# A change to a kernel

A Trainium2 kernel in raw Bass. Each change is traced through the code before it is run; then its result is given, and at the end why.

## The inputs

From the reference program:

~~~python
D_MODEL = 1024
BATCH = 1
SEQ = 256
DEPTH = 1
MIX_WIDTH = D_MODEL
PLE_DIM = 256
DA_WIDTH = MIX_WIDTH // 2
DA_HEADS = 4
DA_V_DIM = DA_WIDTH // DA_HEADS
DA_HEAD_DIM = DA_V_DIM // 2
ROT_DIM = DA_HEAD_DIM // 4
ROPE_THETA = 500000.0
Q_BLOCK = 128
HG_WIDTH = MIX_WIDTH - DA_WIDTH
HG_HEADS = 4
HG_KEY_DIM = HG_WIDTH // HG_HEADS
HG_VAL_DIM = HG_WIDTH // HG_HEADS
CHUNK = 64
D_FF = 2816
CONV_WIDTH = 3
EPS = 1e-6
IN_SPLIT_SIZES = (
    DA_HEADS * 2 * DA_HEAD_DIM,
    DA_HEADS * 2 * DA_HEAD_DIM,
    DA_HEADS * DA_V_DIM,
    HG_HEADS * HG_KEY_DIM,
    HG_HEADS * HG_KEY_DIM,
    HG_HEADS * HG_KEY_DIM,
    HG_HEADS * HG_VAL_DIM,
    HG_HEADS * HG_VAL_DIM,
)
IN_COLS = sum(IN_SPLIT_SIZES)
IN_SPLIT_POINTS = tuple(int(c) for c in np.cumsum(IN_SPLIT_SIZES)[:-1])
HEAD_DIM = 64
FOX_HEADS = 8
DSA_HEADS = 8
IDX_HEADS = 8
IDX_DIM = 32
TOPK_MAX = 256
ROPE_FRACTION = 4
N_SUBLAYERS = 3
NORM_EPS = 1e-6
FOX_WIDTH = FOX_HEADS * HEAD_DIM
def setup_inputs(seed=0):
    out = dict(first_inputs(seed))
    for name, value in second_inputs(seed + 1).items():
        if name != "x":
            out[name + "_2"] = value
    return out
def setup_inputs(seed=0):
    import zlib
    import numpy as np
    out = dict(_drawn_inputs(seed))
    spreads = {}
    factors = {'lam_q1': 8.0,
     'lam_k2': 2.871,
     'hg_lb_gamma': 3.599,
     'hg_norm_g': 2.838,
     'ffn_conv_b': 5.91,
     'norm_ple_g': 7.328,
     'ada_b_2': 3.561,
     'norm_g_2': 4.03,
     'fox_f_bias_2': 64.0,
     'fox_qk_g_2': 8.0,
     'dsa_qk_g_2': 8.0}
    for name, (base, spread) in spreads.items():
        noise = np.random.default_rng([zlib.crc32(name.encode()), seed]).standard_normal(out[name].shape)
        drawn = base * np.exp(spread * noise) if base else spread * noise
        out[name] = jnp.asarray(drawn.astype(out[name].dtype))
    for name, factor in factors.items():
        out[name] = (out[name] * factor).astype(out[name].dtype)
    return out
~~~

## The kernel

This version passes the check below. Parts that the changes do not touch are left out, as marked.

~~~python
from contextlib import ExitStack
import numpy as np
import concourse.bass as bass
from concourse import mybir
ALU = mybir.AluOpType
ACT = mybir.ActivationFunctionType
F32 = mybir.dt.float32
F32R = mybir.dt.float32r
I32 = mybir.dt.int32
BF16 = mybir.dt.bfloat16
AXX = mybir.AxisListType.X
P = 128
S = 256
TT = S // P
D = 1024
KT = D // P
FF = 2816
FSTEP = FF // 256
ADA_UNITS = FSTEP
ADA_TAIL = (9 * D - 256 * FSTEP - 512 * FSTEP) // 256
MOD_AT = [0, 2 * FSTEP, 6 * FSTEP, 9 * KT]
# ... lines 22 to 29 left out
IN1, OUT1, FFN1, PLE, PGATE = 0, 16, 20, 53, 54
# ... lines 31 to 49 left out
LEVEL_AT = [6, 7, 8, 9, 10, 11, 12, 13]
# ... lines 51 to 92 left out
def two_blocks(nc, A, out):
    with ExitStack() as ctx:
# ... lines 95 to 99 left out
        def sem(name):
            if name not in sems:
                sems[name] = ctx.enter_context(nc.semaphore(name))
            return sems[name]
# ... lines 104 to 107 left out
        xT = sb("xT", [KT, S])
        hh = sb("hh", [KT, S], F32R)
        hl = sb("hl", [KT, S], F32R)
# ... lines 111 to 126 left out
        rstd = sb("rstd", [S])
        nb = sb("nb", [KT, S])
# ... lines 129 to 150 left out
        psW = psX[:, 0:3, :]
# ... lines 152 to 248 left out
        def _(sp):
# ... lines 250 to 256 left out
            def rows2(b, w, r0):
                rows = slice(r0, r0 + 256) if isinstance(r0, int) else bass.ds(r0, 256)
                return [(kview(raw[b % 3], 2), w[rows, :].rearrange("(k p) n -> p k n", p=P))]
            def coldyn(b, w, c0):
                if isinstance(c0, int):
# ... lines 262 to 309 left out
            def ada(u, tile, r=0, cols=256, k0=0, ks=KT):
                if not (isinstance(u, int) and u == 0):
                    sp.wait_ge(sem(f"ada{r}_used"), u)
                c0 = P * tile
                c = slice(c0, c0 + cols) if isinstance(c0, int) else bass.ds(c0, cols)
# ... lines 315 to 319 left out
            def ada_tail(v):
                ada(2 * FSTEP + v, MOD_AT[2] + 2 * v)
            def ffn(b, w1, w3, w2, piece, peel):
# ... lines 323 to 327 left out
                if peel > 1:
                    sp.wait_ge(sem("x_ready"), X_OUT2 + 1)
                    piece(0, 2)
                def step(i, more=True):
                    for n, chunk in enumerate((coldyn(b + 2, w1, 256 * i + 256), coldyn(b + 3, w3, 256 * i + 256),
                                               rows2(b + 4, w2, 256 * i))):
                        load(b + 2 + n, chunk, i)
                        if more:
                            piece(i, n)
                step(0, False)
                for i in range(1, peel):
                    step(i)
                with sp.Fori(peel, FSTEP - 2) as i:
                    step(i, peel == 1)
                step(FSTEP - 2, peel == 1)
                load(b + 32, rows2(b + 32, w2, 256 * (FSTEP - 1)))
# ... lines 344 to 354 left out
            for j in range(4):
                load(PGATE + j, cols(PGATE + j, A["w_ple_gate"][0], 256 * j))
                if j == 0:
                    ada_unit(FSTEP - 1)
# ... lines 359 to 362 left out
            for j, (what, c0) in enumerate(IN2_COLS):
# ... lines 364 to 368 left out
                if j < 2:
                    ada_group(FSTEP - 1, j)
# ... lines 371 to 375 left out
            ffn(FFN3, *(A[f"ffn2_{w}_2"][0] for w in ("w1", "w3", "w2")), tail, ADA_TAIL)
# ... lines 377 to 391 left out
        def _(act):
            a_ = nc.scalar
            def hi(b, i=0):
                if isinstance(i, int) and b + 3 * i >= CHUNKS:
                    return
                assert b != HI_POOL
                act.wait_ge(sem(f"raw{b % 3}"), raw_count(b, i))
                if b >= RING:
                    act.wait_ge(sem("wt_used"), b - 2 + 3 * i)
                a_.copy(whi[b % 3][:, :], raw[b % 3][:, :]).then_inc(sem("hi_ready"), 1)
            def squares(m, ks, need):
                for k in ks:
                    act.wait_ge(sem("x_ready"), need(k))
                    a_.activation((nb2 if m == 3 else nb)[:, k, :], xT[:, k, :], ACT.Square).then_inc(sem("sq_ready"), 1)
            def need_pairs(at):
                return lambda k: at + (k // 2 + 1 if k < 7 else 5)
            def norm(m, need, shift, meanwhile=None, first=0):
                if m != 1 and m != 5:
                    a_.preload_act_table_set("natural_log_exp_and_others")
                squares(m, range(first, KT), need)
                if meanwhile:
                    meanwhile()
                act.wait_ge(sem("mean_ready"), m + 1)
                if m == 3:
                    a_.activation(rootv[:, :], psW[:, 2, 0:S], ACT.Ln, bias=eps2).then_inc(sem("ln_done"), 1)
                else:
# ... lines 418 to 424 stand in the diff
                if m == 3:
                    act.wait_ge(sem("mean1_ready"), 1)
                    a_.activation(rootv[:, :], psS[:, 0:S], ACT.Ln, bias=eps).then_inc(sem("final_ln"), 1)
                    act.wait_ge(sem("final_ln"), 1)
                    a_.activation(rootv[:, :], rootv[:, :], ACT.Exp, scale=-0.5).then_inc(sem("final_ready"), 1)
            def level_exp(n):
                act.wait_ge(sem("lev_diff"), n + 1)
                a_.activation(qk[n % 2], qk[n % 2], ACT.Exp).then_inc(sem("lev_exp"), 1)
            act.wait_ge(sem("small_set"), 1)
            norm(0, lambda k: k // 2 + 1, lambda k: zero, lambda: hi(0))
            hi(2)
# ... lines 436 to 444 left out
                                  scale=omlb[:, d:d + 1]).then_inc(sem("lf_ready"), 1)
            def place(n):
                act.wait_ge(sem("lev_mm"), n + 1)
                for t in range(TT):
                    src = psA[:, 2 * (n % 2) + t, :].rearrange("p (h s) -> p h s", h=4)
                    tq = 1 - t if n == 0 else t
                    ins = a_.copy(AT[:, t, :, P * tq:P * tq + P], src)
                ins.then_inc(sem("lev_placed"), 1)
            def log_keys(heads):
                act.wait_ge(sem("ksum_ready"), heads[-1] // 4 + 1)
# ... lines 455 to 468 stand in the diff
                if what in ("zf", "zb"):
                    d = (4 if what == "zb" else 0) + half
                    a_.activation(lf[:, d:d + 2, :], two, ACT.Sigmoid).then_inc(sem("sg_ready"), 1)
                    a_.activation(kin[:, d:d + 2, :], two, ACT.Sigmoid, scale=-1.0).then_inc(sem("in1_read_act"), 1)
                elif what == "g":
                    a_.copy(gT[:, half:half + 2, :], two).then_inc(sem("in1_read_act"), 1)
# ... lines 475 to 480 stand in the diff
                elif j == 13:
                    for t in range(2):
                        a_.copy(hvt[:, t, :], psW[:, t, :]).then_inc(sem("in1_read_act"), 1)
                if j == 3:
                    hi(IN1 + 6)
                    a_.preload_act_table_set("natural_log")
                    log_f(range(4))
                    log_f(range(4, 8))
                    hi(IN1 + 7)
# ... lines 490 to 495 stand in the diff
                    a_.activation(condT, colB("c", 0, 8), ACT.Silu).then_inc(sem("cond_ready"), 1)
                    act.wait_ge(sem("reduced"), 1)
                    a_.activation(trig[:, :, 1, :], red, ACT.Sin).then_inc(sem("act_set"), 1)
                    a_.activation(kr, red, ACT.Abs).then_inc(sem("act_set"), 1)
                    act.wait_ge(sem("act_set"), 2)
                    a_.activation(trig[:, :, 0, :], kr, ACT.Sin, bias=halfpi, scale=-1.0).then_inc(sem("act_set"), 1)
# ... lines 502 to 509 stand in the diff
                a_.activation(hn_sq[:, 2 * half:2 * half + 2, :], hg_src[half], ACT.Square).then_inc(sem(f"{tag[0]}_sq"), 1)
            def norm_root(tag, mean_bank):
                for half in range(2):
                    act.wait_ge(sem(f"{tag}_mean"), half + 1)
                    a_.activation(hn_rt[:, 2 * half:2 * half + 2, :], mean_bank(half).rearrange("p (a s) -> p a s", a=2),
                                  ACT.Ln, bias=eps).then_inc(sem(f"{tag}_ln"), 1)
                for half in range(2):
                    act.wait_ge(sem(f"{tag}_ln"), half + 1)
                    v = hn_rt[:, 2 * half:2 * half + 2, :]
                    a_.activation(v, v, ACT.Exp, scale=-0.5).then_inc(sem(f"{tag}_root"), 1)
# ... lines 520 to 540 left out
            hi(IN1 + 16)
            da_exp(1)
            act.wait_ge(sem("wt_used"), IN1 + 16)
            for t in range(2):
                a_.copy(dvt[:, t, :], psX[:, t, :]).then_inc(sem("in1_read_act"), 1)
            hi(IN1 + 17)
# ... lines 547 to 556 left out
            hi(OUT1 + 2)
# ... lines 558 to 566 left out
            for j in range(1, 4):
                hi(OUT1 + j + 2)
# ... lines 569 to 573 left out
            def ffn(b, f, before_last=None):
                def gate(i):
                    if f == 0:
                        act.wait_ge(sem("conv_ready"), i + 1)
                    else:
                        act.wait_ge(sem("wt_used"), b + 3 * i + (1 if isinstance(i, int) and i == 0 else 0))
                    a_.activation(f_g, f_t if f == 0 else psW[:, 0, :].rearrange("p (a s) -> p a s", a=2),
                                  ACT.Gelu if f == 0 else ACT.Silu).then_inc(sem("ge_ready"), 1)
                def hidden_hi(i, q=0):
                    act.wait_ge(sem("actf_ready"), FSTEP * f + i + 1)
                    a_.copy(oh[:, q:q + 2, :], f_a).then_inc(sem("fhi_ready"), 1)
                def step(i):
                    hi(b + 5, i)
                    act.wait_ge(sem("actf_ready"), FSTEP * f + i + 1)
                    gate(i + 1)
                    if isinstance(i, int):
                        hidden_hi(i + 1, 2)
                        hi(b + 6, i)
                        hi(b + 7, i)
                        return
                    hi(b + 6, i)
                    hi(b + 7, i)
                    act.wait_ge(sem("wt_used"), b + 5 + 3 * i)
                    hidden_hi(i + 1)
                hi(b + 2)
                if f:
                    act.wait_ge(sem("actf_ready"), FSTEP * f)
                gate(0)
                hi(b + 3)
                hi(b + 4)
                hidden_hi(0)
                with act.Fori(0, FSTEP - 2) as i:
                    step(i)
                step(FSTEP - 2)
# ... lines 608 to 613 left out
            hi(PLE + 2)
            for j in range(4):
                hi(PGATE + j + 2)
# ... lines 617 to 619 left out
                if j == 3:
                    act.wait_ge(sem("pg_half"), 1)
                    a_.activation(f_s[:, 1, 0:S], psW[:, 0, 0:S], ACT.Sigmoid).then_inc(sem("pg_sig"), 1)
                    squares(3, range(4, 6), need_pairs(X_PGATE))
                act.wait_ge(sem("wt_used"), PGATE + j + 1)
                if j == 3:
                    a_.activation(f_s[:, 1, S:2 * S], psW[:, 1, 0:S], ACT.Sigmoid).then_inc(sem("pg_sig"), 1)
                else:
                    a_.activation(f_s[:, j % 2, :], psW[:, j % 3, :], ACT.Sigmoid).then_inc(sem("pg_sig"), 1)
# ... lines 629 to 640 left out
            def evict(j):
# ... lines 642 to 645 left out
                if j in NORM_AT:
                    w = 256 if what == "misc" else 512
                    if j:
                        act.wait_ge(sem("m_mean"), NORM_AT.index(j))
# ... lines 650 to 652 left out
                    if what == "dq":
                        half = 2 * (NORM_AT.index(j) - 5)
# ... lines 655 to 664 left out
            for j in range(FOX):
                hi(IN2 + j + 2)
                if j - 1 in NORM_AT:
                    head_rms(NORM_AT.index(j - 1))
# ... lines 669 to 705 left out
            for h in range(8):
                hi(IN2 + FOX + h + 2)
# ... lines 708 to 726 left out
            hi(IN2 + 18)
            head_exp("dsa", 1)
            for h in range(8):
# ... lines 730 to 732 left out
                if h == 1:
                    evict(16)
                    hi(BRANCH)
                if h == 4:
                    evict(17)
                    hi(BRANCH + 1)
# ... lines 739 to 742 left out
            hi(BRANCH + 2)
            act.wait_ge(sem("in2_read_act"), len(ACT_READS))
            for c in range(2):
                if c:
                    hi(BRANCH + 3)
# ... lines 748 to 750 left out
            for c in range(2):
                if c:
                    hi(BRANCH + 4)
                    hi(BRANCH + 5)
                for t in range(2):
                    act.wait_ge(sem("mg_ready"), 2 * c + t + 1)
                    k = 4 * c + 2 * t
                    a_.copy(hh[:, k:k + 2, :], mg).then_inc(sem("mg_hi"), 1)
            for j in range(4):
                hi(OUT2 + j + 2)
# ... lines 761 to 769 left out
        def _(dve):
            v_ = nc.vector
            chain = [0, 0, 0]
            def link(ins):
                chain[0] += 1
                ins.then_inc(sem("dve_link"), 1)
                dve.wait_ge(sem("dve_link"), chain[0] + chain[1] * chain[2])
            def lo(b, i=0):
                if isinstance(i, int) and b + 3 * i >= CHUNKS:
                    return
                if b == HI_POOL:
                    dve.wait_ge(sem("hi_pool"), 1)
                else:
                    dve.wait_ge(sem("hi_ready"), b + 3 * i + (1 if b < HI_POOL else 0))
                v_.tensor_tensor(wlo[b % 3][:, :], raw[b % 3][:, :], whi[b % 3][:, :].bitcast(F32),
                                 ALU.subtract).then_inc(sem("lo_ready"), 1)
            def modulation(pieces, c0, c1):
                dve.wait_ge(sem("ada_fold"), pieces)
                link(v_.tensor_tensor(modT[:, c0:c1], psS[:, 256 + c0:256 + c1], colB("ada_b", c0, c1 - c0), ALU.add))
            def gains(s):
                link(v_.scalar_tensor_tensor(gain2[:, 8 * s:8 * s + 8], modT[:, 24 * s + 8:24 * s + 16], 1.0,
                                             colB("norm_g", 8 * s, 8), ALU.add, ALU.mult))
            def norm(m, gain, shift, between=None):
                dve.wait_ge(sem("root_ready"), m + 1)
                def low(k):
# ... lines 795 to 800 stand in the diff
                if between:
                    between()
                for k in range(KT):
                    low(k)
            v_.memset(ones1k[:, :], 1.0 / D)
            v_.memset(ones128[:, :], 1.0 / P)
            v_.memset(ones[:, :], 1.0)
            v_.memset(zero, 0.0)
            v_.memset(zeros[:, :], 0.0)
            v_.memset(one, 1.0)
            v_.memset(eps2, EPS * EPS)
            v_.memset(halfpi, float(np.pi / 2))
            v_.memset(tiny, 1e-37)
            v_.memset(eps, EPS).then_inc(sem("small_set"), 1)
            for j in range(4):
                dve.wait_ge(sem("x_tr"), j + 1)
                v_.tensor_copy(xT[:, 2 * j:2 * j + 2, :], accv[:, 2 * j:2 * j + 2, :]).then_inc(sem("x_ready"), 1)
            dve.wait_ge(sem("gain_tr"), 1)
            v_.tensor_copy(gain0[:, :], psW[:, 0, 0:8]).then_inc(sem("gain_set"), 1)
            lo(0)
            dve.wait_ge(sem("gain_set"), 1)
            norm(0, lambda k: gain0[:, k:k + 1], lambda k: zero, lambda: lo(1))
# ... lines 823 to 900 left out
            def scaled(n):
                dve.wait_ge(sem("lev_exp"), n + 1)
                qf = qk[n % 2][:, 0, :]
                v_.tensor_tensor(qf, qf, hqT.rearrange("p h s -> p (h s)"), ALU.mult).then_inc(sem("lev_qk"), 1)
            def place(n):
                dve.wait_ge(sem("lev_mm"), n + 1)
                dve.wait_ge(sem("lev_placed"), n)
                for t in range(TT):
                    src = psA[:, 2 * (n % 2) + t, :].rearrange("p (h s) -> p h s", h=4)
                    m = cst("levels")[:, (n - 2) * P:(n - 1) * P] if n <= 7 else ident
                    m = m.bitcast(I32).unsqueeze(1).broadcast_to([P, 4, P])
                    ins = v_.copy_predicated(AT[:, t, :, P * t:P * t + P], m, src)
# ... lines 913 to 923 stand in the diff
                if n >= 3:
                    place(n - 1)
            def rotary(x, table, width, tmp):
                c = trig[:, table, 0, :]
                s = trig[:, table, 1, :]
                if width == 2:
                    c, s = (v.unsqueeze(1).broadcast_to([P, 2, S]) for v in (c, s))
                link(v_.stream_shuffle(tmp, x, SWAP_I if table == 2 else SWAP_A))
                link(v_.tensor_tensor(tmp, tmp, s, ALU.mult))
                link(v_.tensor_tensor(x, x, c, ALU.mult))
# ... lines 934 to 940 left out
            for j, (what, c0) in enumerate(IN1_COLS[:BESIDE1]):
                if j != 5:
                    lo(IN1 + j + 2)
# ... lines 944 to 964 left out
                if j == 4:
# ... lines 966 to 973 left out
                    lo(IN1 + 7)
# ... lines 975 to 977 left out
                if j == 9:
                    dve.wait_ge(sem("act_set"), 3)
# ... lines 980 to 982 left out
                if j in LEVEL_AT:
                    level(LEVEL_AT.index(j))
# ... lines 985 to 997 left out
            def norm_scale(tag, half, gain, silu):
                hs = slice(2 * half, 2 * half + 2)
                dve.wait_ge(sem(f"{tag}_root"), half + 1)
                ins = v_.scalar_tensor_tensor(hn_of[:, hs, :], hg_src[half], gain, hn_rt[:, hs, :], ALU.mult, ALU.mult)
# ... lines 1002 to 1012 left out
            place(7)
            rotate(2)
            da_max(0)
            place(8)
# ... lines 1017 to 1019 left out
            lo(IN1 + 16)
            da_diag(1)
            da_max(2)
            lo(IN1 + 17)
# ... lines 1024 to 1033 left out
            lo(OUT1 + 2)
# ... lines 1035 to 1040 left out
            for half in range(2):
                norm_lo("da", half, 0)
            for j in range(4):
                if j:
                    lo(OUT1 + j + 2)
                if j < 3:
                    dve.wait_ge(sem("wt_used"), OUT1 + j + 1)
                    x = xT[:, 2 * j:2 * j + 2, :]
                    v_.tensor_tensor(x, x, psW[:, j % 3, :].rearrange("p (a s) -> p a s", a=2), ALU.add).then_inc(sem("x_ready"), 1)
            dve.wait_ge(sem("out1_half"), 1)
# ... lines 1051 to 1060 stand in the diff
                    def tap(j):
                        if isinstance(i, int):
                            return colsA[:, 22 * j + 2 * (i + first) + t:22 * j + 2 * (i + first) + t + 1]
                        return colsA[:, bass.ds(2 * i + (22 * j + 2 * first + t), 1)]
                    ft = f_t[:, t, :]
                    link(v_.tensor_scalar(ft, gatep[:, t, :], tap(1), tap(3), ALU.mult, ALU.add))
                    link(v_.scalar_tensor_tensor(ft[:, 1:S], gatep[:, t, 0:S - 1], tap(0), ft[:, 1:S], ALU.mult, ALU.add))
                    ins = v_.scalar_tensor_tensor(ft[:, 0:S - 1], gatep[:, t, 1:S], tap(2), ft[:, 0:S - 1], ALU.mult, ALU.add)
                ins.then_inc(sem("conv_ready"), 1)
            def ada_piece(u, r=0, ks=KT, group=None):
# ... lines 1071 to 1073 left out
                elif isinstance(u, int) and u == 0:
# ... lines 1075 to 1085 left out
                if r or ks == KT:
# ... lines 1087 to 1089 left out
                    c0 = 88 + 16 * group if r else 8 * u + (88 if isinstance(u, int) and u >= 2 * FSTEP else 0)
                    dst = ada_parts[:, c0:c0 + n // 32] if isinstance(c0, int) else ada_parts[:, bass.ds(c0, n // 32)]
                    v_.tensor_reduce(dst, ada_t[:, 0:n].rearrange("p (b k) -> p b k", k=32), AXX, ALU.add).then_inc(sem("ada_part"), 1)
            def hidden(f, nb_, i, first):
                dve.wait_ge(sem("wt_used"), nb_ + 1 + 3 * i)
                dve.wait_ge(sem("ge_ready"), FSTEP * f + 1 + i + first)
                if f > 0 or first:
                    dve.wait_ge(sem("flo_ready"), FSTEP * f + i + first)
                v_.tensor_tensor(f_a, f_g, upp, ALU.mult).then_inc(sem("actf_ready"), 1)
            def hidden_lo(f, i, first, q=0):
                dve.wait_ge(sem("fhi_ready"), FSTEP * f + 1 + i + first)
                dve.wait_ge(sem("actf_ready"), FSTEP * f + 1 + i + first)
                v_.tensor_tensor(ol[:, q:q + 2, :], f_a, oh[:, q:q + 2, :].bitcast(F32), ALU.subtract).then_inc(sem("flo_ready"), 1)
            def piece(f, i, part):
                if f == 0 and part:
                    ada_piece(i + 1)
                if f == 1:
                    ada_piece(i + 1 + FSTEP, part, 4, i + 1)
                if f == 2 and part and isinstance(i, int) and i + 1 < ADA_TAIL:
                    ada_piece(i + 1 + 2 * FSTEP)
            def step(f, b, i):
                last = isinstance(i, int) and i == FSTEP - 2
                if f == 0:
                    conv(f, b + 2, i, 1)
                lo(b + 5, i)
                piece(f, i, 0)
                hidden(f, b + 3, i, 1)
# ... lines 1117 to 1123 stand in the diff
                    hidden_lo(f, i, 1)
            def half_gate(f):
                modulation(f + 1, MOD_AT[f], MOD_AT[f + 1])
                g = modT[:, 48 * f - 32:48 * f - 24]
                link(v_.tensor_scalar(g, g, 0.5, None, ALU.mult))
            def rows_out():
                dve.wait_ge(sem("gate_rows_set"), 2)
                dve.wait_ge(sem("x_rows_set"), 2)
                for g in range(4):
                    half = slice(512 * (g % 2), 512 * (g % 2) + 512)
                    dve.wait_ge(sem("rows_done"), g + 1)
                    link(v_.tensor_tensor(part_sum[:, g, :], psA[:, g, :], grow[:, half], ALU.mult))
                    y = xrow[:, g // 2, half]
                    v_.tensor_tensor(y, y, part_sum[:, g, :], ALU.add).then_inc(sem("out_ready"), 1)
            def ffn(b, f, gate):
                lo(b + 2)
                if f == 0:
                    conv(f, b, 0, 0)
# ... lines 1142 to 1154 stand in the diff
                    step(f, b, i)
                assert chain[0] - start == links, (chain[0] - start, links)
                chain[0], chain[1], chain[2] = start + links * (FSTEP - 2), 0, 0
                if f == 2:
                    half_gate(f)
                    for k in range(KT):
                        v_.tensor_scalar(gdiag[:, k // 4, P * (k % 4):P * (k % 4) + P], ident, modT[:, 64 + k:65 + k], None,
                                         ALU.mult).then_inc(sem("gate_diag"), 1)
# ... lines 1163 to 1170 stand in the diff
                for k in range(KT):
                    if k < KT - 1:
                        dve.wait_ge(sem("acc_done"), (KT - 1) * f + k + 1)
                    else:
                        dve.wait_ge(sem("wt_used"), b + 33)
                    if gate is None:
                        ins = v_.tensor_tensor(xT[:, k, :], xT[:, k, :], acc(k), ALU.add)
# ... lines 1178 to 1183 stand in the diff
            norm(2, lambda k: colA("norm_ple", k), lambda k: zero)
            lo(PLE + 2)
            modulation(1, MOD_AT[0], MOD_AT[1])
            gains(0)
            link(v_.tensor_tensor(gain_f, gain2[:, 0:8], colA("final", 0, 8), ALU.mult))
            link(v_.tensor_tensor(gain_s, colA("final", 0, 8), colA("final", 0, 8), ALU.mult))
            link(v_.tensor_scalar(gain_s, gain_s, eps, 1.0 / D, ALU.add, ALU.mult))
            for k in range(KT):
                v_.tensor_scalar(gsq[:, k, :], ones[:, :], gain_s[:, k:k + 1], None, ALU.mult).then_inc(sem("gsq_ready"), 1)
            for j in range(4):
                lo(PGATE + j + 2)
                dve.wait_ge(sem("pg_sig"), j + 1)
                dve.wait_ge(sem("wt_used"), PLE + 1)
                if j == 3:
                    for t in range(2):
# ... lines 1199 to 1201 left out
                        v_.tensor_tensor(xT[:, 6 + t, :], xT[:, 6 + t, :], sg, ALU.add).then_inc(sem("x_ready"), 1)
# ... lines 1203 to 1206 left out
                v_.tensor_tensor(xT[:, v, :], xT[:, v, :], sg, ALU.add).then_inc(sem("x_ready"), 1)
            norm(3, lambda k: gain_f[:, k:k + 1], lambda k: modT[:, k:k + 1])
            dve.wait_ge(sem("final_ready"), 1)
            for k in range(KT):
                v_.scalar_tensor_tensor(xT[:, k, :], xT[:, k, :], colA("final", k), rootv[:, :],
# ... lines 1212 to 1214 left out
            def normed(n):
# ... lines 1216 to 1218 left out
                gain = {"fq": foxg_q, "fk": colB("foxg", 1), "dq": dsag_q, "misc": colB("dsag", 1)}[what]
                if what in ("fq", "fk"):
                    x = (fq2 if what == "fq" else fk2)[:, 4 * (n // 3):4 * (n // 3) + 4, :].rearrange("p (a b) s -> p a b s", b=2)
                    src, rt = (v.rearrange("p (a s) -> p a s", a=2) for v in (psW[:, NORM_AT[n] % 3, :], m_rt))
                    for half in range(2):
                        r = slice(64 * half, 64 * half + 64)
                        ins = v_.scalar_tensor_tensor(x[r, :, half, :], src[r], gain[r], rt[r], ALU.mult, ALU.mult)
# ... lines 1226 to 1230 left out
                else:
                    dst = dkT
                    src = psW[:, NORM_AT[n] % 3, 0:w]
                v_.scalar_tensor_tensor(dst, src, gain, m_rt[:, 0:w], ALU.mult, ALU.mult).then_inc(sem("in2_read_dve"), 1)
            def rotate_pairs(n):
# ... lines 1236 to 1242 left out
                if n == 2:
                    dve.wait_ge(sem("in2_read_act"), ACT_READS.index(FOX - 1) + 1)
# ... lines 1245 to 1271 left out
            for j in range(FOX):
# ... lines 1273 to 1277 left out
                lo(IN2 + j + 2)
                if j == 0:
                    v_.memset(Fc, 0.0)
                    dve.wait_ge(sem("hlo_ready"), 5 * KT)
# ... lines 1282 to 1290 left out
                if j - 1 in NORM_AT and j != 6:
                    normed(NORM_AT.index(j - 1))
# ... lines 1293 to 1353 left out
            for h in range(8):
                lo(IN2 + FOX + h + 2)
# ... lines 1356 to 1379 left out
                if h in (2, 3):
                    dve.wait_ge(sem("in2_read_act"), ACT_READS.index(FOX + h - 1) + 1)
# ... lines 1382 to 1399 left out
            lo(IN2 + 18)
            head_max("dsa", 1, sc0, sc1)
            out_lo("fox", 0, 1)
            for h in range(8):
# ... lines 1404 to 1407 left out
                if h == 2:
                    lo(BRANCH)
                if h == 5:
                    lo(BRANCH + 1)
                    out_lo("dsa", 1, 0)
            out_lo("dsa", 1, 1)
            for c in range(2):
                lo(BRANCH + 2 * c + 2)
                lo(BRANCH + 2 * c + 3)
                dve.wait_ge(sem("wt_used"), BRANCH + 2 * c + 2)
                for t in range(2):
# ... lines 1419 to 1431 left out
                    v_.tensor_tensor(hl[:, k:k + 2, :], mg, hh[:, k:k + 2, :].bitcast(F32),
                                     ALU.subtract).then_inc(sem("mg_lo"), 1)
            for j in range(4):
                lo(OUT2 + j + 2)
# ... lines 1436 to 1439 left out
                for t in range(2):
# ... lines 1441 to 1444 left out
                    v_.scalar_tensor_tensor(xT[:, k, :], y, modT[:, 40 + k:41 + k],
                                            xT[:, k, :], ALU.mult, ALU.add).then_inc(sem("x_ready"), 1)
# ... lines 1447 to 1449 left out
        def _(pe):
# ... lines 1451 to 1462 left out
            def gemm(b, bank, xh, xl, i=0):
                have(b, i)
                for t in range(2):
                    for k in range(KT):
                        ins = mm3(bank[:, 256 * t:256 * t + 256], (b, KT), lambda w: w[:, k, P * t:P * t + P],
                                  xh[:, k, :], xl[:, k, :], k == 0, k == KT - 1)
                ins.then_inc(sem("wt_used"), 1)
            def gemm_pair(b, banks, m, warm=0, between=None):
                for _w in range(warm):
                    pe.matmul(psW[:, 2, :], zeros[:, :], zeros[:, 0:1].broadcast_to([P, 512]), start=True, stop=True, skip_group_check=True)
                for n in range(2):
                    have(b + n)
                    wh, wl = (kview(x, KT) for x in (whi[(b + n) % 3], wlo[(b + n) % 3]))
                    for k in range(KT):
                        if n == 0:
                            pe.wait_ge(sem("hhi_ready"), KT * m + k + 1)
                        for t in range(2):
                            dst = banks[n][:, 256 * t:256 * t + 256]
                            pe.matmul(dst, wh[:, k, P * t:P * t + P], hh[:, k, :], start=(k == 0 and t == 0), stop=False, skip_group_check=True)
                            pe.matmul(dst, wl[:, k, P * t:P * t + P], hh[:, k, :], start=False, stop=False, skip_group_check=True)
                if between:
                    between()
                for n in range(2):
                    wh = kview(whi[(b + n) % 3], KT)
                    for k in range(KT):
                        if n == 0:
                            pe.wait_ge(sem("hlo_ready"), KT * m + k + 1)
                        for t in range(2):
                            ins = pe.matmul(banks[n][:, 256 * t:256 * t + 256], wh[:, k, P * t:P * t + P], hl[:, k, :],
# ... lines 1492 to 1502 left out
            def gemm_half(b, dst, t):
                if t == 0:
                    have(b)
                for k in range(KT):
                    ins = mm3(dst, (b, KT), lambda w: w[:, k, P * t:P * t + P], hh[:, k, :], hl[:, k, :], k == 0, k == KT - 1)
                return ins
            def gemm_tok512(b, bank, half, t):
                if t == 0:
                    have(b)
                for k in range(4):
                    kk = 4 * half + k
                    ins = mm3t(bank, (b, 4), lambda w: w[:, k, :], hh[:, kk, P * t:P * t + P], hl[:, kk, P * t:P * t + P],
                               kk == 0, kk == KT - 1)
                return ins
            def tok_half(b, dst, t):
                if t == 0:
                    have(b)
                for k in range(KT):
                    ins = mm3t(dst, (b, KT), lambda w: w[:, k, :], hh[:, k, P * t:P * t + P], hl[:, k, P * t:P * t + P], k == 0, k == KT - 1)
# ... lines 1522 to 1526 left out
            def mean(m, k):
                pe.wait_ge(sem("sq_ready"), KT * m + k + 1)
                ins = pe.matmul(psS[:, 0:S], ones1k[:, :], nb[:, k, :], start=(k == 0), stop=(k == KT - 1),
                                skip_group_check=True)
                if k == KT - 1:
                    ins.then_inc(sem("mean_ready"), 1)
            def means(m, ks=range(KT)):
                for k in ks:
                    mean(m, k)
# ... lines 1536 to 1543 left out
            pe.transpose(psW[:, 0, 0:8], rowsG[0:8, :], ident[0:8, 0:8]).then_inc(sem("gain_tr"), 1)
            pe.wait_ge(sem("small_set"), 1)
# ... lines 1546 to 1584 left out
            gemm_pair(IN1, [psW[:, 0, :], psW[:, 1, :]], 0, 0, rows_and_p)
            for j in range(2, BESIDE1):
# ... lines 1587 to 1590 left out
                if j >= 12:
                    for t in range(2):
                        ins = gemm_tok512(IN1 + j, psW[:, t, :], j % 2, t)
                    ins.then_inc(sem("wt_used"), 1)
                else:
                    gemm(IN1 + j, psW[:, j % 3, :], hh, hl)
                if j - 1 in LEVEL_AT:
                    level(LEVEL_AT.index(j - 1))
# ... lines 1599 to 1625 left out
            def out_piece(j, t, ks, start, stop):
                have(OUT1 + j)
                for k in ks:
                    ins = mm3(psW[:, j, 256 * t:256 * t + 256], (OUT1 + j, KT), lambda w: w[:, k, P * t:P * t + P],
# ... lines 1630 to 1632 left out
            gemm_tok512(IN1 + 14, psX[:, 0, :], 0, 0)
            level(7)
            gemm_tok512(IN1 + 14, psX[:, 1, :], 0, 1).then_inc(sem("wt_used"), 1)
# ... lines 1636 to 1638 left out
            gemm_tok512(IN1 + 15, psX[:, 0, :], 1, 0)
            scores(1, 0)
            gemm_tok512(IN1 + 15, psX[:, 1, :], 1, 1).then_inc(sem("wt_used"), 1)
# ... lines 1642 to 1681 left out
            gemm_halves(OUT1 + 3, psW[:, 0:2, 0:S], oh, ol, "out1_half", lambda t: pe.wait_ge(sem("x_ready"), X_OUT1 + 1 + t),
# ... lines 1683 to 1687 left out
            def down(b, i, f, first):
                have(b, i)
                pe.wait_ge(sem("flo_ready"), FSTEP * f + i + first)
# ... lines 1691 to 1700 left out
            def ada_fold(f):
                pe.wait_ge(sem("ada_part"), (FSTEP, 2 * FSTEP, 2 * FSTEP + ADA_TAIL)[f])
# ... lines 1703 to 1705 left out
                                    start=True, stop=True, skip_group_check=True)
                ins.then_inc(sem("ada_fold"), 1)
            def ffn(b, f, m, acc_free):
                if f == 2:
                    gemm_pair(b, [psW[:, 0, :], psW[:, 1, :]], m, 0)
                pe.wait_ge(sem(acc_free[0]), acc_free[1])
                for a in range(4):
                    pe.matmul(psA[:, a, :], zeros[:, :], zeros[:, 0:1].broadcast_to([P, 512]), start=True, stop=False, skip_group_check=True)
                if f < 2:
                    gemm_pair(b, [psW[:, 0, :], psW[:, 1, :]], m, 0)
# ... lines 1716 to 1727 stand in the diff
                    ada_fold(f)
                with pe.Fori(peel, FSTEP - 2) as i:
                    step(i)
                step(FSTEP - 2)
                if f == 2:
                    pe.wait_ge(sem("gate_diag"), KT)
                    for half in range(2):
                        pe.matmul(psX[:, 2 + half, :], ones[:, :], gdiag[:, half, :], start=True, stop=True).then_inc(sem("gate_rows"), 1)
                have(b + 32)
                pe.wait_ge(sem("flo_ready"), FSTEP * (f + 1))
                if f == 2:
                    for g in range(4):
                        for k in range(2):
                            ins = row_products(b + 32, g, k, 2, k == 1)
                        ins.then_inc(sem("rows_done"), 1)
                    return
                for o in range(KT):
                    if o >= 4:
                        pe.wait_ge(sem("x_ready"), X_DOWN[f] + o - 3)
                    for k in range(2):
                        ins = mm3(acc(o), (b + 32, 2), lambda w: w[:, k, P * o:P * o + P], oh[:, 2 + k, :], ol[:, 2 + k, :],
                                  False, k == 1)
# ... lines 1750 to 1760 stand in the diff
            have(PLE)
            for o in range(KT):
                for k in range(2):
                    ins = mm3(accv[:, o, :], (PLE, 2), lambda w: w[:, k, P * o:P * o + P], pTh[:, k, :], pTl[:, k, :],
                              o % 2 == 0 and k == 0, k == 1)
            ins.then_inc(sem("wt_used"), 1)
            gemm_pair(PGATE, [psW[:, 0, :], psW[:, 1, :]], 2)
            gemm(PGATE + 2, psW[:, 2, :], hh, hl)
            def gain_means(ks):
                for k in ks:
                    pe.wait_ge(sem("sq_ready"), KT * 3 + k + 1)
                    ins = pe.matmul(psW[:, 2, 0:S], gsq[:, k, :], nb2[:, k, :], start=(k == 0), stop=(k == KT - 1), skip_group_check=True)
                return ins
            def first_gain_means():
                pe.wait_ge(sem("pg_sig"), 3)
# ... lines 1776 to 1783 stand in the diff
            def head_mean(n):
                w = 256 if IN2_COLS[NORM_AT[n]][0] == "misc" else 512
                pe.wait_ge(sem("m_sq"), n + 1)
                if n:
                    pe.wait_ge(sem("m_root"), n)
                if n == 2:
                    pe.wait_ge(sem("misc_act"), 3)
                pe.matmul(psS[:, 0:w], mean64, m_sq[:, 0:w], start=True, stop=True).then_inc(sem("m_mean"), 1)
            def read_done(j):
                if j in ACT_READS:
                    pe.wait_ge(sem("in2_read_act"), ACT_READS.index(j) + 1)
                else:
                    pe.wait_ge(sem("in2_read_dve"), NORM_AT.index(j) + 1)
            gemm_pair(IN2, [psW[:, 0, :], psW[:, 1, :]], 4, 0)
            head_mean(0)
            for j in range(2, FOX):
# ... lines 1800 to 1802 left out
                if what == "fv":
                    gemm_tok(IN2 + j, psW[:, j % 3, :])
                elif (what, c0) == ("misc", 1):
                    gemm_half(IN2 + j, psW[:, j % 3, 0:S], 0).then_inc(sem("wt_used"), 1)
                else:
                    gemm(IN2 + j, psW[:, j % 3, :], hh, hl)
                if j - 1 in NORM_AT:
                    head_mean(NORM_AT.index(j - 1))
# ... lines 1811 to 1942 left out
            def merged(j, pairs):
                if pairs[0] == 0:
                    have(OUT2 + j)
                for q in pairs:
                    pe.wait_ge(sem("mg_lo"), q + 1)
                    for k in (2 * q, 2 * q + 1):
                        for t in range(2):
                            ins = mm3(psA[:, j, 256 * t:256 * t + 256], (OUT2 + j, KT), lambda w: w[:, k, P * t:P * t + P],
                                      hh[:, k, :], hl[:, k, :], k == 0 and t == 0, k == KT - 1)
# ... lines 1952 to 1956 left out
            gemm(OUT2 + 2, psA[:, 2, :], hh, hl)
            gemm_halves(OUT2 + 3, psX[:, 0:2, 0:S], hh, hl, "out2_half", lambda t: None, lambda: means(5, range(4)))
            means(5, range(4, KT))
            pe.wait_ge(sem("x_ready"), X_OUT2 + KT)
            for t in range(TT):
                for k in range(KT):
                    ins = pe.transpose(psA[:, 2 * t + k // 4, P * (k % 4):P * (k % 4) + P],
                                       xT[:, k, P * t:P * t + P], ident)
# ... lines 1965 to 1986 left out
~~~

## The check

Each version is built for the chip and then run in the instruction-level simulator with its race detector on. The run must end, and the outputs must be finite and agree with the reference within bounds. A version can fail by a data race, a semaphore race, a deadlock, NaN or inf, wrong values, a read of memory that it has not written, or a refusal by the build. The simulator fills memory that was never written with NaN and refuses most reads of bytes that still belong to an earlier tile.

## Change 1, to the kernel above

~~~diff
--- before.py
+++ after.py
@@ -418,7 +418,7 @@
                     a_.activation(rootv[:, :], psS[:, 0:S], ACT.Ln, bias=eps).then_inc(sem("ln_done"), 1)
                 act.wait_ge(sem("ln_done"), m + 1)
                 a_.activation(rstd[:, :], rootv[:, :], ACT.Exp, scale=-0.5).then_inc(sem("root_ready"), 1)
-                for k in range(KT):
+                for k in range(1 if m in (1, 2) else 0, KT):
                     act.wait_ge(sem("hs_ready"), KT * m + k + 1)
                     a_.activation(hh[:, k, :], nb[:, k, :], ACT.Identity,
                                   bias=shift(k)).then_inc(sem("hhi_ready"), 1)
@@ -455,14 +455,14 @@
                 for d in heads:
                     a_.activation(kin[:, d, :], kin[:, d, :], ACT.Ln, bias=tiny, scale=omlb[:, d:d + 1]).then_inc(sem("lnk_ready"), 1)
             for j, (what, c0) in enumerate(IN1_COLS[:BESIDE1]):
-                if j not in (0, 4, 5):
+                if j not in (0, 4, 5, 8):
                     hi(IN1 + j + 2)
                 if j == 5:
                     a_.preload_act_table_set("exp_and_others")
                 bank = psW[:, j % 3, :]
                 half = (j % 2) * 2
                 two = bank.rearrange("p (a s) -> p a s", a=2)
-                if j in LEVEL_AT:
+                if j in LEVEL_AT and j != 8:
                     level_exp(LEVEL_AT.index(j))
                 if j != 12:
                     act.wait_ge(sem("wt_used"), IN1 + j + 1)
@@ -475,6 +475,7 @@
                 elif what == "hq":
                     a_.copy(hqT[:, half:half + 2, :], two).then_inc(sem("in1_read_act"), 1)
                 elif what == "dq":
+                    act.wait_ge(sem("act_set"), 3)
                     a_.activation(qT[:, half:half + 2, :], two, ACT.Copy, scale=0.125).then_inc(sem("in1_read_act"), 1)
                 elif what == "dk":
                     a_.copy(kT[:, half:half + 2, :], two).then_inc(sem("in1_read_act"), 1)
@@ -490,6 +491,9 @@
                     log_keys(range(4))
                     log_keys(range(4, 8))
                 if j == 7:
+                    hi(IN1 + 10)
+                    place(0)
+                    level_exp(2)
                     a_.preload_act_table_set("silu_and_others")
                     act.wait_ge(sem("in1_read_act"), 8)
                     a_.activation(gT, gT, ACT.Silu).then_inc(sem("g_ready"), 1)
@@ -502,8 +506,8 @@
                     act.wait_ge(sem("lam_ready"), 2)
                     a_.preload_act_table_set("natural_log_exp_and_others")
                     a_.activation(lamt[:, 2:4], lamt[:, 0:2], ACT.Exp).then_inc(sem("lam_exp"), 1)
-                if j in LEVEL_AT[1:3]:
-                    place(LEVEL_AT.index(j) - 1)
+                if j == 8:
+                    place(1)
             hg_src = [psA[:, 2 + h, :].rearrange("p (a s) -> p a s", a=2) for h in range(2)]
             def norm_square(tag, half, count):
                 act.wait_ge(sem(tag[1]), count)
@@ -795,6 +799,9 @@
                     dve.wait_ge(sem("hhi_ready"), KT * m + k + 1)
                     v_.scalar_tensor_tensor(hl[:, k, :], nb[:, k, :], shift(k), hh[:, k, :].bitcast(F32),
                                             ALU.add, ALU.subtract).then_inc(sem("hlo_ready"), 1)
+                if m in (1, 2):
+                    v_.scalar_tensor_tensor(hh[:, 0, :], xT[:, 0, :], gain(0), rstd[:, :],
+                                            ALU.mult, ALU.mult).then_inc(sem("hhi_ready"), 1)
                 for k in range(KT):
                     v_.scalar_tensor_tensor(nb[:, k, :], xT[:, k, :], gain(k), rstd[:, :],
                                             ALU.mult, ALU.mult).then_inc(sem("hs_ready"), 1)
@@ -913,11 +920,11 @@
                 ins.then_inc(sem("lev_placed"), 1)
             nlev = len(LEVELS) + 2
             def level(n):
-                if n == 0:
-                    scaled(0)
+                if n in (0, 2):
+                    scaled(n)
                 if n + 1 < nlev - 1:
                     diffs(n + 1)
-                if n:
+                if n not in (0, 2):
                     scaled(n)
                 if n == nlev - 2:
                     rotate(0)
@@ -1051,10 +1058,10 @@
             v_.tensor_tensor(xT[:, 6, :], xT[:, 6, :], psW[:, 0, 0:S], ALU.add).then_inc(sem("x_ready"), 1)
             dve.wait_ge(sem("wt_used"), OUT1 + 4)
             v_.tensor_tensor(xT[:, 7, :], xT[:, 7, :], psW[:, 1, 0:S], ALU.add).then_inc(sem("x_ready"), 1)
-            gatep = psW[:, 0, :].rearrange("p (a s) -> p a s", a=2)
             upp = psW[:, 1, :].rearrange("p (a s) -> p a s", a=2)
             def conv(f, nb_, i, first):
                 dve.wait_ge(sem("wt_used"), nb_ + 1 + 3 * i)
+                gatep = psW[:, 2 if first and isinstance(i, int) and i == 0 else 0, :].rearrange("p (a s) -> p a s", a=2)
                 if first:
                     dve.wait_ge(sem("ge_ready"), FSTEP * f + i + first)
                 for t in range(2):
@@ -1117,7 +1124,8 @@
                 if last:
                     hidden_lo(f, i, 1, 2)
                     piece(f, i, 1)
-                lo(b + 6, i)
+                if not last or f == 2:
+                    lo(b + 6, i)
                 if not last:
                     piece(f, i, 1)
                     lo(b + 7, i)
@@ -1142,13 +1150,18 @@
                 piece(f, -1, 0)
                 lo(b + 3)
                 hidden(f, b + 1, 0, 0)
-                piece(f, -1, 1)
+                if f:
+                    piece(f, -1, 1)
                 lo(b + 4)
                 hidden_lo(f, 0, 0)
-                peel = ADA_TAIL - 1 if f == 2 else 0
+                if f == 0:
+                    piece(f, -1, 1)
+                peel = (1, 0, ADA_TAIL - 1)[f]
                 for i in range(peel):
                     step(f, b, i)
-                links, start = [12, 7, 0][f], chain[0]
+                links = [12, 7, 0][f]
+                chain[0] -= links * peel
+                start = chain[0]
                 chain[1] = links
                 with dve.Fori(peel, FSTEP - 2) as i:
                     chain[2] = i
@@ -1163,8 +1176,6 @@
                 step(f, b, FSTEP - 2)
                 if f == 1:
                     half_gate(f)
-                    gains(1)
-                    gains(2)
                 if f == 2:
                     rows_out()
                     return
@@ -1178,6 +1189,11 @@
                     else:
                         ins = v_.scalar_tensor_tensor(xT[:, k, :], acc(k), gate(k), xT[:, k, :], ALU.mult, ALU.add)
                     ins.then_inc(sem("x_ready"), 1)
+                    if k == 3:
+                        lo(b + 33)
+                if f == 1:
+                    gains(1)
+                    gains(2)
                 lo(b + 34)
             norm(1, lambda k: colA("norm_ffn", k), lambda k: zero)
             ffn(FFN1, 0, None)
@@ -1716,12 +1732,13 @@
                 if f == 1:
                     pe.wait_ge(sem("final_ready"), 1)
                 def step(i):
-                    pe.wait_ge(sem("ge_ready" if f else "conv_ready"), FSTEP * f + i + 1)
-                    gemm(b + 2, psW[:, 0, :], hh, hl, i)
+                    if f or not isinstance(i, int) or i:
+                        pe.wait_ge(sem("ge_ready" if f else "conv_ready"), FSTEP * f + i + 1)
+                    gemm(b + 2, psW[:, 2 if f == 0 and isinstance(i, int) and i == 0 else 0, :], hh, hl, i)
                     pe.wait_ge(sem("actf_ready"), FSTEP * f + i + 1)
                     gemm(b + 3, psW[:, 1, :], hh, hl, i)
                     down(b + 4, i, f, 1)
-                peel = ADA_TAIL if f == 2 else 0
+                peel = (1, 0, ADA_TAIL)[f]
                 for i in range(peel):
                     step(i)
                 if f == 2:
@@ -1750,11 +1767,10 @@
                     ins.then_inc(sem("acc_done" if o < KT - 1 else "wt_used"), 1)
                     if o == 2 - f:
                         ada_fold(f)
-                    if o >= 3 and f < 2:
-                        mean(2 * f + 2, o - 3)
-                if f < 2:
-                    for k in range(KT - 3, KT):
-                        mean(2 * f + 2, k)
+                    if o >= 6:
+                        mean(2 * f + 2, o - 6)
+                for k in range(2, KT):
+                    mean(2 * f + 2, k)
             means(1, range(4, KT))
             ffn(FFN1, 0, 1, ("da_of", 2))
             pe.wait_ge(sem("x_ready"), X_FFN1 + KT)
@@ -1776,8 +1792,10 @@
                 pe.wait_ge(sem("gsq_ready"), KT)
                 gain_means(range(4))
             gemm_halves(PGATE + 3, psW[:, 0:2, 0:S], hh, hl, "pg_half", lambda t: pe.wait_ge(sem("pg_sig"), 1 + t), first_gain_means)
-            gain_means(range(4, KT)).then_inc(sem("mean_ready"), 1)
+            gain_means(range(4, KT - 1))
             for k in range(KT):
+                if k == 3:
+                    gain_means([KT - 1]).then_inc(sem("mean_ready"), 1)
                 ins = pe.matmul(psS[:, 0:S], ones1k[:, :], nb2[:, k, :], start=(k == 0), stop=(k == KT - 1), skip_group_check=True)
             ins.then_inc(sem("mean1_ready"), 1)
             ffn(FFN2, 1, 3, ("x_ready", X_PGATE + 5))
~~~

### Trace

1. The hunks in order:
   - ACT `norm`: for m 1 and 2 the `hh` loop starts at k=1 (`hhi_ready`, `hs_ready`).
   - ACT IN1 loop: `hi(IN1 + 10)` and `level_exp(2)` leave j=8.
   - ACT "dq": a new wait `act_set` 3.
   - ACT j=7: gains `hi(IN1 + 10)` and `level_exp(2)`, and `place(0)` moves ahead of the Silu. `place(1)` stays at j=8.
   - DVE `norm`: for m 1 and 2 it writes `hh[:, 0, :]` and increments `hhi_ready`.
   - DVE `level(2)`: `scaled(2)` precedes `diffs(3)`.
   - DVE `conv`: bank `psW[:, 2]` for peeled step 0.
   - DVE `step`: on the last step with f<2, `lo(b + 6, i)` is dropped.
   - DVE `ffn`: for f=0 `piece(f, -1, 1)` moves after `hidden_lo`. Peel is (1,0,ADA_TAIL-1), with a `chain` correction.
   - DVE tail: `gains(1)`, `gains(2)` move after the x adds, and `lo(b + 33)` comes at k=3.
   - PE `step`: bank 2 and no `conv_ready` wait for f=0, i=0. Peel is 1.
   - PE tail: `mean` moves later.
   - PE final means: `gain_means([7])` is placed between psS matmuls.

2. `hh[:, 0, :]` for m=1. DVE waits `root_ready` 2, writes `hh[:,0]` (`hhi_ready` 8→9), then writes `nb` 0..7 (`hs_ready` 9..16). ACT starts at k=1, waits `hs_ready` 10 and increments to 10. The total stays 8 per norm. Could ACT's increment meet PE's wait for 9 first? It needs `hs_ready` 10, raised by a DVE instruction behind the `hh` write. The Trainium skill describes the VectorE queue as strict FIFO, and the next op starts only after the pipe drains unless it is not held. Both writes are ops of one engine, and the later one raises the count on completion. This closes the count.

3. Values and hazards of that write. The shift is `zero` in `norm(1, ...)` and `norm(2, ...)`, so `xT*gain*rstd` equals what ACT's Identity stored, rounded into F32R. `low(0)` waits `hhi_ready` KT*m+1 before reading `hh`. Old readers are PE matmuls and DVE's own `low(0)` of the previous norm, whose `hlo_ready` PE waited for. `mean_ready` m+1 is attached to a later PE matmul, ACT's Ln and Exp wait on it in turn, and DVE waits `root_ready`, so the reads are over. For m=2 the base is 16, reached before since `low` of m=1 waited for 16. All operands are SBUF and full-partition.

4. Weight ring at ACT j=7. `hi(IN1+10)` waits `wt_used` IN1+8, already met by j=7's own wait for IN1+8. Order of hi: j=6 gives IN1+8, j=7 gives IN1+9 then IN1+10, j=8 none, j=9 gives IN1+11. `hi_ready` stays in chunk order.

5. Level pipeline, by hand. DVE j=6: `scaled(0)`, `diffs(1)`. ACT j=7 start: `level_exp(1)` needs `lev_diff` 2, which is met. PE after `gemm(IN1+7)`: `level(0)`, giving `lev_mm` 1. ACT `place(0)` needs 1. DVE j=7: `diffs(2)`, then `scaled(1)`. ACT `level_exp(2)` needs `lev_diff` 3, met by that `diffs(2)`. Is there a cycle? ACT has already done `hi(IN1+9)` and `level_exp(1)`, which DVE's j=7 needs. `gemm(IN1+7)` uses chunks converted at j=5. The printed wait for `act_set` in DVE is at j=9. DVE lines before `level` at j=7 are left out, so a wait there for a later ACT product cannot be excluded by text. No printed line makes one.

6. DVE j=8: `scaled(2)` waits `lev_exp` 3, supplied at ACT j=7, so it no longer depends on `diffs(3)`. `diffs(3)` goes to `qk[1]`, the other slot. ACT j=9 `level_exp(3)` waits `lev_diff` 4, given at DVE j=8. DVE `place(2)` waits `lev_placed` 2, given by ACT `place(0)` and `place(1)`. The counts close.

7. "dq" waits `act_set` 3, raised by ACT in j=7. Could a dq chunk come at j≤7? `log_f` at j=3 needs zf and zb for all 8 heads (four chunks). The Silu of `gT` at j=7 waits `in1_read_act` 8 and needs both g chunks, and `scaled(0)` at j=6 reads `hqT`, two chunks. Those fill j=0..7, so dq is at 8 or later and the wait is satisfiable. Whether `AT` shares bytes with `red` or `kr`, now that `place(0)` precedes the trig ops, is in left-out allocation lines.

8. Bank 2 in the first FFN. The last reader of `psW[:,2]` is the DVE x add of OUT1 j=2. PE's `means(1, ...)` wait on `sq_ready`, which waits on all x adds, so PE's write follows. PE step 0: gate 1 goes to bank 2 without waiting. Gate 0 sits in bank 0 until `conv(f, b, 0, 0)`. Step 1 waits `conv_ready` 2 and writes bank 0, which conv 0 has read. DVE reads bank 2 with first=1 and i=0 only, after `wt_used` b+3. At i=9 both sides use bank 0. For f=2 the peeled PE steps keep the wait since `f` is true. No mismatch is found.

9. Link counts. At f=0 the peeled step adds 12, then `chain[0] -= 12`, and `start` is the value before the peel. At register i=1 the wait is start+1+12, as needed. After the loop `start + 12*9` covers steps 0..8 (one peeled, eight looped). The conv part gives four links for any i. `ada_piece(1)` has its body partly left out, but no printed line gives u=1 another link count. f=1 subtracts 0 and f=2 has 0 links.

10. `piece(f, -1, 1)` later for f=0. SP needs `ada0_used` 1 for unit 1, after load b+5 or so. DVE reaches the piece after `lo(b+4)`, whose load is in SP's step 0, and `hidden_lo(0)`, fed by ACT `hidden_hi(0)` after `hi(b+4)`. None needs a load behind unit 1.

11. `lo(b+33)`. b+6+27 = b+33, so the same chunk is converted once, still before b+34. The `hi_ready` count uses `b < HI_POOL`. ACT calls `hi(0)` then `hi(2)` and asserts it never meets HI_POOL, so the pool chunk is early and b+33 lies past it. Does SP stall on it? Its load(b+34) needs lo of b+31 only, done at step 8, and the unit behind it for the last ada piece, `ada_unit(FSTEP - 1)` or `ada_group(FSTEP - 1, j)`, follows b+34 at most. So DVE's last piece is fed before the postponed lo. The x adds 0..3 need `acc_done` 1..4, and PE gives these with no wait on b+33.

12. Moved gains at f=1: `half_gate` has filled `modT` to 66 columns, `gains(2)` reads up to 64, and `norm(4)` comes later, after linked waits.

13. PE tail means. At o=6 and 7 come mean 0 and 1, then 2..7, each k once. `start` at k=0 comes after `ada_fold` at o=2 or 1, so psS bits are not disturbed in mid-group. DVE's psS read in `half_gate(1)` precedes its first x add, and mean 0 waits for a square of x, so there is no bank collision.

14. Final means. psS k=0..2 run before `gain_means([7])`. Their squares were already waited for, psS was last read before `gsq_ready`, and psW 2 and psS are different banks. `mean_ready` sits on the closing matmul of psW 2, and `mean1_ready` is last. Nothing opens.

15. Every printed count, bank and chunk order closes. The riskiest new access is DVE's write of `hh[:, 0, :]`, closed by `dve.wait_ge(sem("root_ready"), m + 1)`. What remains is unseen aliasing of `AT` and a possible unseen wait at DVE j=7. The forecast is a pass.

Verdict before the run: it passes the check (chance of passing: 80 in 100).

### Result

The version failed with a data race.

~~~text
RaceCondition: Single-core race (core 0)
READ(nb) without proper synchronization with prior op WRITE(nb) which is DVE instruction #227, but this READ is only synchronized with DVE instructions through #226.
Prior Instruction I-1827 : DVE TensorScalarPtr out=[dt.float32@nb_set:[[2048, 128], [1, 256]]] in=[dt.float32@xT_set:[[2048, 128], [1, 256]], dt.float32@colsA_set+96:[[122, 128], [1, 1]], dt.float32@rstd_set:[[256, 128], [1, 256]]] op0=AluOpType.mult reverse0=False op1=AluOpType.mult reverse1=False apply_transpose=False is_tensor_scalar_addr=False is_scalar_tensor_tensor=True is_tensor_tensor_scan=False negate_second_output=False  update:S[hs_ready]++1
Current Instruction I-1836 : DVE TensorScalarPtr wait:S[hhi_ready]>=9 out=[dt.float32r@hl_set:[[2048, 128], [1, 256]]] in=[dt.float32@nb_set:[[2048, 128], [1, 256]], dt.float32@small_set+1:[[64, 128], [1, 1]], dt.float32@hh_set:[[2048, 128], [1, 256]]] op0=AluOpType.add reverse0=False op1=AluOpType.subtract reverse1=False apply_transpose=False is_tensor_scalar_addr=False is_scalar_tensor_tensor=True is_tensor_tensor_scan=False negate_second_output=False  update:S[hlo_ready]++1
~~~

## Trying a fix

The message pairs two DVE instructions of one norm. The prior is the write of `nb[:, 0, :]`, #227, updating `hs_ready`; the current is `low(0)`, which waits for `hhi_ready` 9 = KT * 1 + 0 + 1 and reads `nb`. Before the change ACT raised that count after waiting for `hs_ready` 9, so it also vouched for `nb`. Now the added DVE write of `hh[:, 0, :]`, placed directly before the `nb` loop, raises `hhi_ready` to 9. It covers DVE only through #226, and program order does not complete a read after write. Step 3 checked only the `hh` read. The repair here adds a wait for `hs_ready` KT * m + 1 before `low(0)`. The same slip exists for m=2 with count 17. Placing the wait in `low` covers both and keeps DVE's early `hh` write. For k of 1 and up, ACT's increment still follows its wait for the matching `nb` write.

~~~diff
--- before.py
+++ after.py
@@ -797,4 +797,6 @@
                 dve.wait_ge(sem("root_ready"), m + 1)
                 def low(k):
+                    if k == 0 and m in (1, 2):
+                        dve.wait_ge(sem("hs_ready"), KT * m + 1)
                     dve.wait_ge(sem("hhi_ready"), KT * m + k + 1)
                     v_.scalar_tensor_tensor(hl[:, k, :], nb[:, k, :], shift(k), hh[:, k, :].bitcast(F32),
~~~

The waits for `hs_ready` 9 and 17 cover the writes of `nb[:, 0, :]`, while `hhi_ready` still covers `hh`. Their increments come from DVE instructions already issued, so no cycle arises, and later `hs_ready` increments follow the counted ones. No count changes. The remaining risk is a second fault hidden in the FFN bank change, the moved `lo(b + 33)` or the final means, all after this point; their printed orders close, so passing is likely. Chance of passing: 85 in 100.

The patched version passed the check.

The pass confirms that `low(0)` lacked an order after the write of `nb[:, 0, :]`, and that the rest of change 1 holds under the check; the patched version was not run on a chip. This is a cure: a real completion wait that adds no other order and gives up no part of the change. Writing `hh[:, 0, :]` between the `nb` writes for k=0 and k=1 would have been another place, since ACT's first increment waits for the k=1 write.

## Why change 1 failed

The deciding rule is that program order on DVE does not order a write before a later read. The Trainium skill's VectorE page likewise says that the DRAIN does not make such a read safe. Before the change, a wait passed on through ACT protected DVE's read of its own `nb` write.

On a chip, seven `nb` writes (k=1..7) stand between the pair. The VectorE page measured that one intervening DVE op removes the stale read, so harm is not expected there. That is a measurement on other ops.

The trace in hindsight. Step 3 went wrong. It says that `low(0)` waits for `hhi_ready` "before reading `hh`" and never lists the other produced operand, `nb[:, k, :]`, in the same instruction.

Step 2 followed the moved increment but used it only to close the count. It leaned on FIFO order and the drain, which settle nothing for a same-engine read after a write.

The removed trip k=0 of ACT's loop carried `act.wait_ge(sem("hs_ready"), KT * m + k + 1)`. Listing the waits lost with it would have shown that nothing replaced it for DVE's read.

Step 15 then called `root_ready` the closing line for the riskiest access. That wait precedes the `nb` write and cannot order it with `low(0)`. The two risks that step 15 kept open, aliasing of `AT` and an unseen wait at DVE j=7, did not stop the patched version.

Step 5 also has a slip: it says that `gemm(IN1+7)` uses chunks converted at j=5, but ACT prints `hi(IN1 + 7)` under `if j == 3:` and skips its loop-top `hi` at j=5. The chunk is ready no later for that, so the slip does not bear on the race.

To carry over. When a semaphore increment moves from one engine to another, list every operand that the old wait covered through the first engine's waits, and check that each write is still ordered before the new increment or has its own wait.
